# A change to a kernel

A Trainium2 kernel in Tile. Each change is traced through the code before it is run; then its result is given, and at the end why.

## The inputs

From the reference program:

~~~python
D_MODEL = 1024
BATCH = 1
SEQ = 256
DEPTH = 2
MIX_A = D_MODEL // 2
RET_HEADS = 4
RET_HEAD_DIM = (D_MODEL - MIX_A) // RET_HEADS
RET_WIDTH = RET_HEADS * RET_HEAD_DIM
IN_COLS = 2 * MIX_A + 4 * RET_WIDTH
CONV_WIDTH = 31
RET_CHUNK = 128
ROPE_BASE = 10000.0
S5_GROUP = 16
S5_GROUPS = D_MODEL // S5_GROUP
S5_STATE = 64
D_FF = 4 * D_MODEL
N_EVEN = (DEPTH + 1) // 2
N_ODD = DEPTH // 2
EPS = 1e-6
DEPTH_2 = 1
MEM_LEN = 256
GLA_HEADS = 4
GLA_DK = 64
GLA_DV = 128
GLA_RANK = 16
GLA_TAU = 16.0
GLA_CHUNK = 64
GLA_QK = GLA_HEADS * GLA_DK
GLA_V = GLA_HEADS * GLA_DV
FOX_HEADS = 4
FOX_HD = 128
FOX_W = FOX_HEADS * FOX_HD
FOX_BLOCK = 128
MEM_HEADS = 4
MEM_HD = 128
MEM_W = MEM_HEADS * MEM_HD
N_BRANCH = 3
BRANCH_W = 512
D_FF_2 = -(-8 * D_MODEL // (3 * 256)) * 256
IN_SIZES = (GLA_QK, GLA_QK, GLA_V, GLA_V, GLA_RANK,
            FOX_W, FOX_W, FOX_W, FOX_HEADS,
            MEM_W,
            N_BRANCH * D_MODEL)
IN_WIDTH = sum(IN_SIZES)
def setup_inputs(seed=0):
    out = dict(first_inputs(seed))
    for name, value in second_inputs(seed + 1).items():
        if name != "x":
            out[name + "_2"] = value
    return out
def setup_inputs(seed=0):
    import zlib
    import numpy as np
    out = dict(_drawn_inputs(seed))
    spreads = {}
    factors = {'conv_b': 8.0,
     'cln_g': 5.587,
     'cln_b': 8.0,
     's5_lam_re': 64.0,
     'g_mix_2': 3.464,
     'b_gla_a_2': 3.838,
     'g_gla_out_2': 8.0,
     'b_fox_f_2': 5.384,
     'g_fox_q_2': 8.0,
     'g_fox_k_2': 23.315,
     'g_mem_2': 8.0,
     'g_mem_q_2': 8.0,
     'g_mem_k_2': 8.0,
     'b_gate_2': 2.913,
     'g_ffn_2': 11.907}
    for name, (base, spread) in spreads.items():
        noise = np.random.default_rng([zlib.crc32(name.encode()), seed]).standard_normal(out[name].shape)
        drawn = base * np.exp(spread * noise) if base else spread * noise
        out[name] = jnp.asarray(drawn.astype(out[name].dtype))
    for name, factor in factors.items():
        out[name] = (out[name] * factor).astype(out[name].dtype)
    return out
~~~

## The kernel

This version passes the check below. Parts that the changes do not touch are left out, as marked.

~~~python
import math
from contextlib import ExitStack, contextmanager
import numpy as np
import concourse.bass as bass
from concourse import mybir
F32 = mybir.dt.float32
F32R = mybir.dt.float32r
U8 = mybir.dt.uint8
I32 = mybir.dt.int32
AF = mybir.ActivationFunctionType
ALU = mybir.AluOpType
MT = bass.MemoryType
T = 256
# ... lines 14 to 30 left out
    fox = np.zeros((128, 1), np.float32)
# ... lines 32 to 64 left out
    bc = []
# ... lines 66 to 74 left out
def constants():
# ... lines 76 to 84 left out
    G = np.exp(lg[:, None, None] * dist) * 128 ** -0.5
    G = G.reshape(4, 2, 128, T).transpose(2, 0, 1, 3).reshape(128, 2048)
    ident = np.eye(128)
# ... lines 88 to 92 left out
    const = np.concatenate([ident, cosT, sinT, G, scan, causal, sel.reshape(128, 512)], 1).astype(np.float32)
    s, c = np.arange(128)[:, None], np.arange(128)[None, :]
# ... lines 95 to 104 stand in the diff
    def sb(self, shape, dt=F32, tag=None):
# ... lines 106 to 113 stand in the diff
        w = self.wr.tile([128, 2048], F32, name=self.name("w"), tag="w")[:, :kn * n].rearrange("p (k n) -> p k n", n=n)
        self.nc.sync.dma_start(w, src)
        return w
    def split(self, w, kn, n):
        hi = self.wh.tile([128, 2048], F32R, name=self.name("hi"), tag="hi")[:, :kn * n].rearrange("p (k n) -> p k n", n=n)
        lo = self.wh.tile([128, 2048], F32R, name=self.name("lo"), tag="lo")[:, :kn * n].rearrange("p (k n) -> p k n", n=n)
        self.nc.scalar.activation(hi, w, AF.Copy)
        self.nc.vector.tensor_tensor(lo, w, hi.bitcast(F32), op=ALU.subtract)
        return hi, lo
    def piece(self, name, j, k0=0, kn=8, n=256):
        src = self.I[name][j][:, k0:k0 + kn, :]
        return self.split(self.load(src, kn, n), kn, n)
    def hilo(self, hi, lo, h):
        self.nc.scalar.activation(hi, h, AF.Copy)
        self.nc.vector.tensor_tensor(lo, h, hi.bitcast(F32), op=ALU.subtract)
    def mm3(self, ps, sh, sl, mh, ml, start, stop):
        mm = self.nc.tensor.matmul
        mm(ps, sh, mh, start=start, stop=False, skip_group_check=True)
        mm(ps, sh, ml, start=False, stop=False, skip_group_check=True)
        mm(ps, sl, mh, start=False, stop=stop, skip_group_check=True)
    def lin(self, ps, W, act, ks, start=True, stop=True, cols=(0, 1)):
        for n, (k, ka) in enumerate(ks):
            for ci, c in enumerate(cols):
                s = slice(c * 128, c * 128 + 128)
                self.mm3(ps[:, ci], W[0][:, k, s], W[1][:, k, s], act[0][:, ka], act[1][:, ka],
                         start and n == 0 and ci == 0, stop and n == len(ks) - 1 and ci == len(cols) - 1)
    def lin_tok(self, ps, W, act):
        for k in range(8):
            for c in range(2):
                s = slice(c * 128, c * 128 + 128)
                self.mm3(ps[:, c], act[0][:, k, s], act[1][:, k, s], W[0][:, k], W[1][:, k],
                         k == 0 and c == 0, k == 7 and c == 1)
    def rsqrt(self, r, ms):
        nc = self.nc
        shape = list(r.shape)
# ... lines 149 to 155 left out
    def rms(self, x):
        nc = self.nc
        acc = None
        for i in range(4):
            sq = self.sb([128, 2, T])
            nc.scalar.activation(sq, x[:, 2 * i:2 * i + 2], AF.Square)
            if acc is not None:
                nc.vector.tensor_tensor(sq, sq, acc, op=ALU.add)
            acc = sq
        ps = self.ps()
        for c in range(2):
            nc.tensor.matmul(ps[:, :T], self.inv1024, acc[:, c], start=c == 0, stop=c == 1)
        r = self.sb([128, T])
        self.rsqrt(r, ps[:, :T])
        return r
    def col(self, name, i=0, n=1):
        a = VEC[name][0] + i
        return self.vec[:, a:a + n]
    def normed(self, x, r, g, shift=None):
        nc = self.nc
        hh, hl = self.sb([128, 8, T], F32R, "h"), self.sb([128, 8, T], F32R, "h")
        for c in range(8):
            h = self.sb([128, T])
            nc.vector.scalar_tensor_tensor(h, x[:, c], g[:, c:c + 1], r, op0=ALU.mult, op1=ALU.mult)
            if shift is None:
                self.hilo(hh[:, c], hl[:, c], h)
            else:
                nc.scalar.activation(hh[:, c], h, AF.Identity, bias=shift[:, c:c + 1])
                nc.vector.scalar_tensor_tensor(hl[:, c], h, shift[:, c:c + 1], hh[:, c].bitcast(F32), op0=ALU.add, op1=ALU.subtract)
        return hh, hl
    def dump(self, name, ap):
        if name in self.dbg:
            self.nc.sync.dma_start(self.dbg[name], ap)
    def setup(self):
# ... lines 190 to 192 left out
        self.ident = self.keep([128, 128], "ident")
# ... lines 194 to 207 left out
        self.crep = self.keep([128, 8, 32], "crep")
        nc.vector.tensor_scalar_mul(self.crep, a[:, :, None].to_broadcast([128, 8, 32]), 0.5)
# ... lines 210 to 216 stand in the diff
            for q in range(4):
                nc.tensor.matmul(ps[32 * q:32 * q + 32], self.crep[:, k], w[:, 512 * q:512 * q + 512], start=k == 0, stop=k == 7,
                                 tile_position=(0, 32 * q))
            yield
        t = self.sb([128, 512])
        nc.vector.transpose(t, ps)
        nc.vector.tensor_tensor(self.mod[l][:, 16 * grp:16 * grp + 16], t.rearrange("p (c i) -> p c i", i=32)[:, :, 0],
                                self.col("ada_b", 48 * l + 16 * grp, 16), op=ALU.add)
        yield
    def modv(self, l, which):
        return self.mod[l][:, 8 * which:8 * which + 8]
    def modg(self, l, which, norm):
        g = self.keep([128, 8], self.name("modg"))
        self.nc.vector.scalar_tensor_tensor(g, self.modv(l, which), 1.0, self.col("norm_g", 16 * l + 8 * norm, 8),
                                            op0=ALU.add, op1=ALU.mult)
        return g
    def residual(self, x, j, ps, gate):
        for c in range(2):
            n = 2 * j + c
            self.nc.vector.scalar_tensor_tensor(x[:, n], ps[:, c], gate[:, n:n + 1], x[:, n], op0=ALU.mult, op1=ALU.add)
    @contextmanager
    def phase(self, **bufs):
        old = dict(self.pools)
        with ExitStack() as es:
            for t, b in bufs.items():
# ... lines 242 to 251 stand in the diff
        nc.gpsimd.memset(apad[:, :, 271:288], 0.0)
        cw = self.sb([128, 124])
# ... lines 254 to 261 stand in the diff
        acc = self.sb([128, 4, T])
# ... lines 263 to 266 left out
        def conv(n):
            for _ in range(n):
                if not taps:
                    return
                tau, ch = taps.pop(0)
                w = cw[:, 31 * ch + tau:31 * ch + tau + 1]
                src = apad[:, ch, tau:tau + T]
                if tau == 0:
# ... lines 275 to 290 stand in the diff
                nc.vector.tensor_tensor(t1, ps, bc(cst[:, 0], slice(0, 128)), op=ALU.mult)
                nc.vector.tensor_tensor(t2[lo], ps[hi], bc(cst[:, 1], hi), op=ALU.mult)
                nc.vector.tensor_tensor(t2[hi], ps[lo], bc(cst[:, 1], lo), op=ALU.mult)
                nc.vector.tensor_tensor(dst[:, 2 * j:2 * j + 2], t1, t2, op=ALU.add)
                conv(16)
            qk.append(dst)
        q, k = qk
# ... lines 298 to 327 stand in the diff
            nc.vector.tensor_tensor(r, r, po, op=ALU.mult)
            nc.vector.tensor_tensor(r, r, gs, op=ALU.mult)
# ... lines 330 to 335 stand in the diff
        xc = acc
        nc.vector.tensor_tensor(xc, acc, mu[:, None, :].to_broadcast([128, 4, T]), op=ALU.subtract)
        var = self.ps()[:, :T]
        for ch in range(4):
# ... lines 340 to 347 left out
        for ch in range(4):
            z, t = self.sb([128, T]), self.sb([128, T])
            nc.vector.tensor_tensor(z, xc[:, ch], r, op=ALU.mult)
            nc.vector.tensor_scalar(z, z, cg[:, ch:ch + 1], cg[:, 4 + ch:5 + ch], op0=ALU.mult, op1=ALU.add)
            nc.scalar.activation(t, z, AF.Tanh)
            nc.vector.scalar_tensor_tensor(t, t, 1.0, z, op0=ALU.add, op1=ALU.mult)
# ... lines 354 to 365 stand in the diff
            hid[q] = hh, hl
            for j in range(4):
                ps = self.pair()
                self.lin(ps, self.piece(f"fc1_{l}", 4 * q + j), h, K8)
                r = self.sb([128, 2, T])
# ... lines 371 to 383 stand in the diff
                fc1(q + 1)
            fc2(q)
    def tiny(self, shape=(128, 64), dt=F32):
        self.nt = getattr(self, "nt", 0) + 1
        return self.prep.tile(list(shape), dt, name=f"tiny{self.nt}")
    def cmul(self, eng, o, a, b, t):
        tt = eng.tensor_tensor
        tt(t[0], a[0], b[0], op=ALU.mult)
        tt(t[1], a[1], b[1], op=ALU.mult)
        tt(o[0], t[0], t[1], op=ALU.subtract)
        tt(t[0], a[0], b[1], op=ALU.mult)
        tt(t[1], a[1], b[0], op=ALU.mult)
        tt(o[1], t[0], t[1], op=ALU.add)
    def exp_exact(self, out, z):
# ... lines 398 to 407 left out
        for k in (720, 120, 24, 6, 2, 1):
# ... lines 409 to 429 stand in the diff
        v.tensor_tensor(z, lr, dt, op=ALU.mult)
        self.exp_exact(mag, z)
        yield
# ... lines 433 to 437 left out
        c2 = float(np.float32(2 * math.pi - c1))
# ... lines 439 to 464 stand in the diff
        v.reciprocal(den, den)
        v.tensor_tensor(n, nr, lr, op=ALU.mult)
        v.tensor_tensor(a, ni, li, op=ALU.mult)
        v.tensor_tensor(n, n, a, op=ALU.add)
        v.tensor_tensor(f[0], n, den, op=ALU.mult)
        v.tensor_tensor(n, ni, lr, op=ALU.mult)
# ... lines 471 to 537 stand in the diff
            Bb = [work([128, 4, 16], f"Bb{k}") for k in range(2)]
            Bx = [work([128, 4, 4, 16], f"Bx{k}") for k in range(2)]
            tb = [work([128, 4, 16], f"tb{k}") for k in range(2)]
            self.cmul(nc.gpsimd, Bb, B, [f[k][:, g, None].to_broadcast([128, 4, 16]) for k in range(2)], tb)
            for k in range(2):
# ... lines 543 to 551 stand in the diff
                    nc.tensor.matmul(o[:, 0:128], Bx[k][:, e, 0:2].rearrange("p d c -> p (d c)"), Vf[:, e, k], start=k == 0, stop=k == 1,
# ... lines 553 to 556 left out
            if i % 8 == 0:
                Ks = work([128, 8, 144], "Ks")
            nc.scalar.copy(Ks[:, i % 8], pk[:, 0:144])
            if i % 8 == 7:
                Kd = self.Kd[i // 8].rearrange("(i e) c l -> e c i l", e=4)
                for e in range(4):
                    r0 = 32 * e
                    nc.sync.dma_start(Kd[e, :, :, 128:240], Ks[r0:r0 + 16, :, 0:112])
# ... lines 565 to 583 stand in the diff
            for s4 in range(2):
# ... lines 585 to 588 left out
                src = ps.rearrange("p (s i c) -> p s i c", s=4, i=8)
                if s4:
                    v.tensor_copy(o, src)
# ... lines 592 to 597 stand in the diff
                nc.tensor.transpose(ps[:, 128 * i:128 * i + 128], H2[:, 4 * i4 + i].rearrange("p s c -> p (s c)"), self.ident)
            o = U[:, 4 * i4:4 * i4 + 4].rearrange("p i x -> p (i x)")
            o2 = Ur[:, 4 * i4:4 * i4 + 4].rearrange("p i e j -> p (i e) j")[:, :, ::-1]
# ... lines 601 to 618 stand in the diff
            for s in range(8):
                nc.sync.dma_start(Mt[16 * s:16 * s + 16].rearrange("c i e n -> c (i e) n"),
# ... lines 621 to 675 left out
            if ip % 4 == 3:
                ih = ip // 4
                for t2 in range(2):
                    po = self.ps().rearrange("p (t e j) -> p t e j", t=4, e=4)
                    for t in range(4):
# ... lines 681 to 704 stand in the diff
            h = self.sb([128, T])
            self.nc.vector.scalar_tensor_tensor(h, x[:, c], g[:, c:c + 1], r, op0=ALU.mult, op1=ALU.mult)
            self.nc.scalar.activation(u[:, c % 2, :, c // 2], h.rearrange("p (j s) -> p s j", s=8), AF.Identity, bias=shift[:, c:c + 1])
        return u
# ... lines 709 to 719 left out
            nc.vector.scalar_tensor_tensor(dst[:, 2 * n:2 * n + 2], ps, g, r, op0=ALU.mult, op1=ALU.mult)
# ... lines 721 to 727 stand in the diff
        return r
# ... lines 729 to 735 left out
    def softmax_out(self, po, L, v, hd, qb, nk):
# ... lines 737 to 742 left out
        pt = self.ps()[:, :128 * nk]
# ... lines 744 to 746 left out
        nc.scalar.copy(p, pt)
        for b in range(nk):
# ... lines 749 to 755 stand in the diff
        self.heads(mk, "w_mkv", (0, 1), h, self.col("g_mem_k"))
        self.tok(mv, "w_mkv", (2, 3), h)
        return mk, mv
    def block2(self, x, h, mk, mv):
        nc, v = self.nc, self.nc.vector
        tt = v.tensor_tensor
        K8 = [(k, k) for k in range(8)]
# ... lines 763 to 780 left out
        ps = self.ps()[:, :T]
        W = self.piece("w_small", 0, n=128)
# ... lines 783 to 792 left out
        for b in range(2):
            nc.tensor.transpose(pc[:, 4 * b:4 * b + 4], cum[:, 128 * b:128 * b + 128], self.ident[0:4, 0:4])
        cq = self.sb([128, 2, 4])
# ... lines 796 to 802 stand in the diff
            nc.scalar.activation(la[:, c], pa[:, c], AF.Identity, bias=self.col("b_gla_a", c))
# ... lines 804 to 809 left out
# ... lines 810 to 815 stand in the diff
        v.scalar_tensor_tensor(qi, ps, 0.125, ep, op0=ALU.mult, op1=ALU.mult)
        ps = self.pair()
        self.lin(ps, self.piece("w_in2", 1), h, K8)
        tt(ki, ps, en, op=ALU.mult)
        tt(ko, ps, eo, op=ALU.mult)
# ... lines 821 to 838 left out
        nc.scalar.copy(kt, pT)
        S = self.sb([128, 2, 3, T])
# ... lines 841 to 847 stand in the diff
                    d, e = slice(64 * a, 64 * a + 64), slice(128 * a, 128 * a + 128)
# ... lines 849 to 853 left out
        for c in range(2):
            pg = self.pair()
            self.lin(pg, self.piece("w_in2", 4 + c), h, K8)
            t, gs = self.sb([128, 2, T]), self.sb([128, 2, T])
# ... lines 858 to 864 stand in the diff
                for b in range(2):
                    nc.tensor.matmul(po[:, a, 128 * b:128 * b + 128], gv[:, b, vs], P[:, a, c, b], start=a == 0 and b == 0, stop=False, skip_group_check=True)
                for n in range(1, 4):
                    ts = slice(64 * n, 64 * n + 64)
                    nc.tensor.matmul(po[:, a, ts], S[:, c, n - 1, 128 * a:128 * a + 128], qi[:, c, ts], start=False,
                                     stop=a == 1 and n == 3, skip_group_check=True)
            r = self.headnorm(po)
            for a in range(2):
# ... lines 873 to 884 stand in the diff
# ... lines 885 to 889 left out
                    v.scalar_tensor_tensor(L, pl, cq[:, qb, hd:hd + 1], causal[:, T - nk:], op0=ALU.add, op1=ALU.add)
                    self.softmax_out(po[:, a, 128 * qb:128 * qb + 128], L, fv, hd, qb, qb + 1)
# ... lines 892 to 901 stand in the diff
                    pl = self.ps()[:, :T]
                    nc.tensor.matmul(pl, mq[:, hd, 128 * qb:128 * qb + 128], mk[:, hd], start=True, stop=True)
                    L = self.sb([128, T])
                    nc.scalar.copy(L, pl)
                    self.softmax_out(po[:, a, 128 * qb:128 * qb + 128], L, mv, hd, qb, 2)
# ... lines 907 to 912 stand in the diff
                ps = self.pair()
                self.lin(ps, self.piece("w_in2", 14 + 4 * i + j), h, K8)
# ... lines 915 to 920 stand in the diff
                W = self.piece("w_br", i * 2 + j, kn=4, n=512)
# ... lines 922 to 930 left out
        for j in range(4):
            ps = self.pair()
            self.lin(ps, self.piece("w_out2", j), (mh, ml), K8)
            v.scalar_tensor_tensor(x[:, 2 * j:2 * j + 2], ps, 0.5, x[:, 2 * j:2 * j + 2], op0=ALU.mult, op1=ALU.add)
# ... lines 935 to 941 stand in the diff
            j0, nj = parts[q]
# ... lines 943 to 949 stand in the diff
                nc.scalar.activation(t, pg, AF.Tanh, scale=0.5)
                v.scalar_tensor_tensor(t, t, 1.0, pg, op0=ALU.add, op1=ALU.mult)
# ... lines 952 to 966 left out
    def build(self, stop=None):
        nc = self.nc
        with ExitStack() as es:
# ... lines 970 to 1010 stand in the diff
                for c in range(8):
# ... lines 1012 to 1022 stand in the diff
# ... lines 1023 to 1026 left out
    I = {n[3:-5]: nc.dram_tensor(n, a.shape, mybir.dt.from_np(a.dtype), kind="ExternalInput").ap() for n, a in arrays.items()}
# ... lines 1028 to 1033 left out
~~~

## The check

Each version is built for the chip and then run in the instruction-level simulator with its race detector on. The run must end, and the outputs must be finite and agree with the reference within bounds. A version can fail by a data race, a semaphore race, a deadlock, NaN or inf, wrong values, a read of memory that it has not written, or a refusal by the build. The simulator fills memory that was never written with NaN and refuses most reads of bytes that still belong to an earlier tile. Tile gives a tile its slot at its first write; tiles of one tag take their slots in the order in which the code first writes them, while other ready work may be reordered; a deadlock over slots is found when the kernel is built.

## Change 1, to the kernel above

~~~diff
--- before.py
+++ after.py
@@ -95,10 +95,23 @@
     gm = ((s // 64 == c // 64) & (s <= c)).astype(np.float32)
     return {"const": np.ascontiguousarray(const), "gmask": gm}
 C_ID, C_COS, C_SIN, C_G, C_SCAN, C_CAUSAL, C_SEL = 0, 128, 384, 640, 2688, 2944, 3200
+class Fill:
+    def __init__(self, *gens):
+        self.gens = list(gens)
+    def step(self, n=1):
+        while n and self.gens:
+            try:
+                next(self.gens[0])
+                n -= 1
+            except StopIteration:
+                self.gens.pop(0)
+    def drain(self):
+        self.step(1 << 30)
 class K:
     def __init__(self, tc, I, out, dbg):
         self.tc, self.nc, self.I, self.out, self.dbg = tc, tc.nc, I, out, dbg or {}
         self.n = 0
+        self.mark = lambda label: None
     def name(self, p):
         self.n += 1
         return f"{p}{self.n}"
@@ -106,8 +119,8 @@
         n = int(np.prod(shape[1:])) * (1 if dt == U8 else 4)
         tag = tag or ("s8" if n > 4096 else "s4" if n > 2048 else "s2" if n > 1024 else "s1" if n > 256 else "s0")
         return self.pools[tag].tile(shape, dt, name=self.name(tag), tag=tag)
-    def ps(self, shape=(128, 512)):
-        return self.psum.tile(list(shape), F32, name=self.name("ps"), tag="ps")
+    def ps(self, tag="at"):
+        return self.psum[tag].tile([128, 512], F32, name=self.name(tag), tag=tag)
     def keep(self, shape, name, dt=F32):
         return self.cpool.tile(shape, dt, name=name)
     def load(self, src, kn, n):
@@ -210,7 +223,7 @@
         self.mod = [self.keep([128, 48], f"mod{l}") for l in range(2)]
     def ada(self, l, grp):
         nc = self.nc
-        ps = self.ps()
+        ps = self.ps("f")
         for k in range(8):
             w = self.wr.tile([128, 2048], F32, name=self.name("w"), tag="w")
             nc.sync.dma_start(w, self.I["ada"][l, grp, k])
@@ -242,10 +255,14 @@
                 self.pools[t] = es.enter_context(self.tc.tile_pool(name=self.name("phase"), bufs=b))
             yield
         self.pools = old
-    def pair(self):
-        return self.ps().rearrange("p (c t) -> p c t", c=2)
+    def pair(self, tag="mm"):
+        return self.ps(tag).rearrange("p (c t) -> p c t", c=2)
     def mixer0(self, x, h, fill):
         nc = self.nc
+        piece = self.piece
+        def step_piece(*a):
+            fill.step(self.rate)
+            return piece(*a)
         K8 = [(k, k) for k in range(8)]
         apad = self.sb([128, 4, 288])
         nc.gpsimd.memset(apad[:, :, 0:15], 0.0)
@@ -254,8 +271,8 @@
         nc.vector.tensor_scalar_mul(cw, self.col("conv_w", 0, 124), 0.5)
         for j in range(2):
             pv, pg = self.pair(), self.pair()
-            self.lin(pv, self.piece("w_in", j), h, K8)
-            self.lin(pg, self.piece("w_in", 2 + j), h, K8)
+            self.lin(pv, step_piece("w_in", j), h, K8)
+            self.lin(pg, step_piece("w_in", 2 + j), h, K8)
             t = self.sb([128, 2, T])
             nc.scalar.activation(t, pg, AF.Tanh, scale=0.5)
             nc.vector.scalar_tensor_tensor(apad[:, 2 * j:2 * j + 2, 15:271], t, 1.0, pv, op0=ALU.add, op1=ALU.mult)
@@ -275,16 +292,15 @@
                     nc.vector.tensor_scalar(acc[:, ch], src, w, self.col("conv_b", ch), op0=ALU.mult, op1=ALU.add)
                 else:
                     nc.vector.scalar_tensor_tensor(acc[:, ch], src, w, acc[:, ch], op0=ALU.mult, op1=ALU.add)
+        self.mark("m0.ret")
         cst = self.sb([128, 2, T])
         nc.sync.dma_start(cst, self.I["const"][:, C_COS:C_COS + 512].rearrange("p (a t) -> p a t", a=2))
-        G = self.sb([128, 4, 2, T])
-        nc.sync.dma_start(G, self.I["const"][:, C_G:C_G + 2048].rearrange("p (h m t) -> p h m t", h=4, m=2))
         qk = []
         for s in range(2):
             dst = self.sb([128, 4, T])
             for j in range(2):
                 ps = self.pair()
-                self.lin(ps, self.piece("w_in", 4 + 2 * s + j), h, K8)
+                self.lin(ps, step_piece("w_in", 4 + 2 * s + j), h, K8)
                 t1, t2 = self.sb([128, 2, T]), self.sb([128, 2, T])
                 bc = lambda a, p: a[p][:, None, :].to_broadcast([len(range(*p.indices(128))), 2, T])
                 lo, hi = slice(0, 64), slice(64, 128)
@@ -298,30 +314,32 @@
         v = self.sb([128, 2, 512])
         for j in range(2):
             ps = self.pair()
-            self.lin_tok(ps, self.piece("w_in", 8 + j), h)
+            self.lin_tok(ps, step_piece("w_in", 8 + j), h)
             nc.scalar.copy(v[:, :, 256 * j:256 * j + 256], ps)
             conv(16)
         ch_, cl_ = self.sb([128, 8, T], F32R), self.sb([128, 8, T], F32R)
         for j in range(2):
+            G = self.sb([128, 2, 2, T])
+            nc.sync.dma_start(G, self.I["const"][:, C_G + 1024 * j:C_G + 1024 * j + 1024].rearrange("p (h m t) -> p h m t", h=2, m=2))
             pg = self.pair()
-            self.lin(pg, self.piece("w_in", 10 + j), h, K8)
+            self.lin(pg, step_piece("w_in", 10 + j), h, K8)
             t, gs = self.sb([128, 2, T]), self.sb([128, 2, T])
             nc.scalar.activation(t, pg, AF.Tanh, scale=0.5)
             nc.scalar.mul(gs, pg, 0.5)
             nc.vector.scalar_tensor_tensor(gs, t, 1.0, gs, op0=ALU.add, op1=ALU.mult)
-            po = self.pair()
+            po = self.pair("at")
             for c in range(2):
                 hd = 2 * j + c
-                pS = self.pair()
+                pS = self.pair("at")
                 for m in range(2):
                     nc.tensor.matmul(pS[:, m], k[:, hd, 128 * m:128 * m + 128], q[:, hd], start=True, stop=True)
                 p = self.sb([128, 2, T])
-                nc.vector.tensor_tensor(p, pS, G[:, hd], op=ALU.mult)
+                nc.vector.tensor_tensor(p, pS, G[:, c], op=ALU.mult)
                 for m in range(2):
                     nc.tensor.matmul(po[:, c], v[:, m, 128 * hd:128 * hd + 128], p[:, m], start=m == 0, stop=m == 1)
             sq = self.sb([128, 2, T])
             nc.scalar.activation(sq, po, AF.Square)
-            pm = self.pair()
+            pm = self.pair("at")
             nc.tensor.matmul(pm, self.inv128, sq, start=True, stop=True)
             r = self.sb([128, 2, T])
             self.rsqrt(r, pm)
@@ -330,6 +348,7 @@
             self.hilo(ch_[:, 4 + 2 * j:6 + 2 * j], cl_[:, 4 + 2 * j:6 + 2 * j], r)
             conv(16)
         conv(1000)
+        self.mark("m0.ln")
         mu = self.ps()[:, :T]
         for ch in range(4):
             nc.tensor.matmul(mu, self.inv512, acc[:, ch], start=ch == 0, stop=ch == 3)
@@ -354,12 +373,12 @@
             self.hilo(ch_[:, ch], cl_[:, ch], t)
         for j in range(4):
             ps = self.pair()
-            self.lin(ps, self.piece("w_out", j), (ch_, cl_), [(k, k) for k in (4, 5, 6, 7, 0, 1, 2, 3)])
+            self.lin(ps, step_piece("w_out", j), (ch_, cl_), [(k, k) for k in (4, 5, 6, 7, 0, 1, 2, 3)])
             self.residual(x, j, ps, self.modv(0, 2))
     def ffn(self, x, h, l, fill):
         nc = self.nc
         K8 = [(k, k) for k in range(8)]
-        acc = [self.pair() for _ in range(4)]
+        acc = [self.pair("at") for _ in range(4)]
         hid = {}
         def fc1(q):
             hh, hl = self.sb([128, 8, T], F32R), self.sb([128, 8, T], F32R)
@@ -371,13 +390,13 @@
                 nc.scalar.activation(r, ps, AF.Relu)
                 nc.vector.tensor_tensor(r, r, r, op=ALU.mult)
                 self.hilo(hh[:, 2 * j:2 * j + 2], hl[:, 2 * j:2 * j + 2], r)
-                next(fill, None)
+                fill.step(self.rate)
         def fc2(q):
             for j in range(4):
                 self.lin(acc[j], self.piece(f"fc2_{l}", j, 8 * q), hid[q], K8, start=q == 0, stop=q == 3)
                 if q == 3:
                     self.residual(x, j, acc[j], self.modv(l, 5))
-                next(fill, None)
+                fill.step(self.rate)
         fc1(0)
         for q in range(4):
             if q < 3:
@@ -409,21 +428,31 @@
             v.scalar_tensor_tensor(p, p, 1.0 / k, r, op0=ALU.add, op1=ALU.mult)
         v.tensor_scalar(sc, n, 8388608.0, 1065353216.0, op0=ALU.mult, op1=ALU.add)
         v.scalar_tensor_tensor(out, p, 1.0, sc.bitcast(F32), op0=ALU.add, op1=ALU.mult)
-    def s5_prep(self, eng):
+    def powers(self, PW, u, n, t):
+        nc, v = self.nc, self.nc.vector
+        nc.gpsimd.memset(PW[0][:, 0], 1.0)
+        nc.gpsimd.memset(PW[1][:, 0], 0.0)
+        for k in range(2):
+            nc.scalar.copy(PW[k][:, 1], u[k])
+        m = 1
+        while m < n:
+            bc = [PW[k][:, m:m + 1].to_broadcast([128, m, 64]) for k in range(2)]
+            self.cmul(v, [PW[k][:, m + 1:2 * m + 1] for k in range(2)], [PW[k][:, 1:m + 1] for k in range(2)], bc, [t[k][:, :m] for k in range(2)])
+            m *= 2
+    def s5_prep(self, ev, ew):
         nc, I, v = self.nc, self.I, self.nc.vector
         dram = lambda shape, n: self.dram.tile(list(shape), F32, name=n)
         self.Wd = [dram([128, 4, 256], f"Wd{i}") for i in range(16)]
         self.Vd = [dram([128, 4, 256], f"Vd{i}") for i in range(16)]
         self.Kd = [dram([32, 16, 240], f"Kd{i}") for i in range(2)]
-        self.Ed = dram([128, 2, 64, 32], "Ed")
-        Qd = dram([2, 8, 64, 128], "Qd")
+        self.Ed = [dram([128, 2, 16, 32], f"Ed{i}") for i in range(4)]
+        work = lambda shape, tag: self.prep.tile(shape, F32, name=self.name(tag), tag=tag)
         lr, li, ls = self.tiny(), self.tiny(), self.tiny()
         nc.sync.dma_start(lr, I["lam_re"])
         nc.sync.dma_start(li, I["lam_im"])
         for d in range(2):
             src = I["lstep"][d]
             nc.sync.dma_start(ls[64 * d:64 * d + 64], bass.AP(tensor=src.tensor, offset=src.offset, ap=[[0, 64], [1, 64]]))
-        work = lambda shape, tag: self.prep.tile(shape, F32, name=self.name(tag), tag=tag)
         v.tensor_scalar_min(lr, lr, -1e-4)
         dt, mag, z, th, n, a = (self.tiny() for _ in range(6))
         self.exp_exact(dt, ls)
@@ -439,26 +468,21 @@
         for cc in (c1, c2, 2 * math.pi - c1 - c2):
             v.scalar_tensor_tensor(th, n, -cc, th, op0=ALU.mult, op1=ALU.add)
         v.tensor_scalar(th, th, -3.1415925, 3.1415925, op0=ALU.max, op1=ALU.min)
-        u = [self.tiny(), self.tiny()]
+        u, ab = [self.tiny(), self.tiny()], [self.tiny(), self.tiny()]
         hp = self.tiny([128, 1])
         v.memset(hp, math.pi / 2)
         nc.scalar.activation(u[1], th, AF.Sin)
         nc.scalar.activation(a, th, AF.Abs)
         nc.scalar.activation(u[0], a, AF.Sin, scale=-1.0, bias=hp[:, 0:1])
-        PW = [self.tiny([128, 9, 64]) for _ in range(2)]
-        t = [work([128, 8, 64], "tv0"), work([128, 8, 64], "tv1")]
-        nc.gpsimd.memset(PW[0][:, 0], 1.0)
-        nc.gpsimd.memset(PW[1][:, 0], 0.0)
         for k in range(2):
-            v.tensor_tensor(PW[k][:, 1], mag, u[k], op=ALU.mult)
-        for m in (1, 2, 4):
-            bc = [PW[k][:, m:m + 1].to_broadcast([128, m, 64]) for k in range(2)]
-            self.cmul(v, [PW[k][:, m + 1:2 * m + 1] for k in range(2)], [PW[k][:, 1:m + 1] for k in range(2)], bc, [t[k][:, :m] for k in range(2)])
+            v.tensor_tensor(ab[k], mag, u[k], op=ALU.mult)
+        PW = [work([128, 9, 64], w) for w in ("V", "W")]
+        t = [work([128, 8, 64], "tw0"), work([128, 8, 64], "tw1")]
+        self.powers(PW, ab, 8, t)
         yield
-        den, f = self.tiny(), [self.tiny(), self.tiny()]
-        nr = self.tiny()
-        v.tensor_scalar_sub(nr, PW[0][:, 1], 1.0)
-        ni = PW[1][:, 1]
+        den, f, nr = self.tiny(), [self.tiny(), self.tiny()], self.tiny()
+        v.tensor_scalar_sub(nr, ab[0], 1.0)
+        ni = ab[1]
         v.tensor_tensor(den, lr, lr, op=ALU.mult)
         v.tensor_tensor(n, li, li, op=ALU.mult)
         v.tensor_tensor(den, den, n, op=ALU.add)
@@ -471,67 +495,51 @@
         v.tensor_tensor(a, nr, li, op=ALU.mult)
         v.tensor_tensor(n, n, a, op=ALU.subtract)
         v.tensor_tensor(f[1], n, den, op=ALU.mult)
-        q0 = [work([128, 8, 64], f"qw{k}") for k in range(2)]
+        q0 = [work([128, 8, 64], f"tv{k}") for k in range(2)]
         bc = [f[k][:, None, :].to_broadcast([128, 8, 64]) for k in range(2)]
         self.cmul(v, q0, [PW[k][:, 0:8] for k in range(2)], bc, t)
+        Q, PV = ([self.tiny([128, 8, 64]) for _ in range(2)] for _ in range(2))
         for k in range(2):
-            q = work([128, 8, 64], "bw0")
-            nc.scalar.copy(q[64:128], q0[k][64:128])
-            nc.scalar.copy(q[0:64], q0[k][0:64, ::-1])
-            ps = self.ps()
-            for b in range(4):
-                nc.tensor.transpose(ps[:, 128 * b:128 * b + 128], q[:, 2 * b:2 * b + 2].rearrange("p s g -> p (s g)"), self.ident)
-            qs = work([128, 4, 128], "bw1")
-            nc.scalar.copy(qs.rearrange("p b x -> p (b x)"), ps)
-            nc.sync.dma_start(Qd[k].rearrange("(b s) g x -> (s g) b x", s=2), qs)
-        yield
-        PV = [self.tiny([128, 8, 64]) for _ in range(2)]
-        for k in range(2):
+            nc.scalar.copy(Q[k][0:64], q0[k][0:64, ::-1])
+            nc.scalar.copy(Q[k][64:128], q0[k][64:128])
             nc.scalar.copy(PV[k][0:64], PW[k][0:64, 1:9])
             nc.scalar.copy(PV[k][64:128], PW[k][64:128, 8:0:-1])
         yield
-        ph = []
-        for m in range(8):
-            if m >= 3:
-                ph.append(u)
+        for m in range(3):
             w = [self.tiny(), self.tiny()]
             self.cmul(v, w, u, u, [den, nr])
             u = w
-        for b in range(4):
-            g = slice(16 * b, 16 * b + 16)
-            E = work([128, 2, 16, 32], ("V", "W")[b % 2])
-            nc.gpsimd.memset(E[:, 0, :, 0], 1.0)
-            nc.gpsimd.memset(E[:, 1, :, 0], 0.0)
-            for k in range(2):
-                v.tensor_copy(E[:, k, :, 1], ph[0][k][:, g])
-            for n in range(1, 5):
-                m = 1 << n
-                te = [work([128, 16, 16], f"tv{k}") for k in range(2)]
-                self.cmul(eng, [E[:, k, :, m:2 * m] for k in range(2)], [E[:, k, :, 0:m] for k in range(2)],
-                          [ph[n][k][:, g, None].to_broadcast([128, 16, m]) for k in range(2)], [te[k][:, :, :m] for k in range(2)])
-            nc.sync.dma_start(self.Ed[:, :, g], E)
-            yield
+        e8 = [work([128, 9, 64], w) for w in ("Ks", "Wt")]
+        self.powers(e8, u, 8, t)
+        e4 = [work([128, 5, 64], f"tv{k}") for k in range(2)]
+        self.powers(e4, [e8[k][:, 8] for k in range(2)], 4, t)
         v.tensor_tensor(mag, mag, mag, op=ALU.mult)
         v.tensor_tensor(mag, mag, mag, op=ALU.mult)
         self.rho = self.keep([128, 64], "rho")
         v.tensor_tensor(self.rho, mag, mag, op=ALU.mult)
+        yield
+        for b in range(4):
+            g = slice(16 * b, 16 * b + 16)
+            E = work([128, 2, 16, 4, 8], ("V", "W")[b % 2])
+            te = [work([128, 16, 4, 8], f"tw{k}") for k in range(2)]
+            hi = [e4[k][:, 0:4, g].rearrange("p a g -> p g a")[:, :, :, None].to_broadcast([128, 16, 4, 8]) for k in range(2)]
+            lo = [e8[k][:, 0:8, g].rearrange("p a g -> p g a")[:, :, None, :].to_broadcast([128, 16, 4, 8]) for k in range(2)]
+            self.cmul(v, [E[:, 0], E[:, 1]], hi, lo, te)
+            nc.sync.dma_start(self.Ed[b].rearrange("p k g j -> p (k g j)"), E.rearrange("p k g a b -> p (k g a b)"))
+            yield
+        fl = lambda a: a.rearrange("p g t c -> p g (t c)")
         for i in range(16):
             g = slice(4 * i, 4 * i + 4)
-            V = work([128, 4, 2, 8, 16], "V")
-            tv = [work([128, 4, 8, 16], f"tv{k}") for k in range(2)]
             bc = self.prep.tile([128, 4, 4, 16], F32, name=self.name("bc"), tag="bc", bufs=2)
             nc.sync.dma_start(bc.rearrange("p a g c -> p (a g c)"), I["bc"][:, i].rearrange("p a n -> p (a n)"))
             B, C = (bc[:, 0], bc[:, 2]), (bc[:, 1], bc[:, 3])
-            cb = [C[k][:, :, None, :].to_broadcast([128, 4, 8, 16]) for k in range(2)]
-            pb = [PV[k][:, :, g].rearrange("p t g -> p g t")[:, :, :, None].to_broadcast([128, 4, 8, 16]) for k in range(2)]
-            tt = eng.tensor_tensor
-            tt(tv[0], cb[0], pb[0], op=ALU.mult)
-            tt(tv[1], cb[1], pb[1], op=ALU.mult)
-            tt(V[:, :, 0], tv[0], tv[1], op=ALU.subtract)
-            tt(tv[0], cb[1], pb[0], op=ALU.mult)
-            tt(tv[1], cb[0], pb[1], op=ALU.mult)
-            fl = lambda a: a.rearrange("p g t c -> p g (t c)")
-            v.scalar_tensor_tensor(fl(V[:, :, 1]), fl(tv[0]), -1.0, fl(tv[1]), op0=ALU.mult, op1=ALU.subtract)
+            ob = [4, 8, 16]
+            over = lambda x: [x[k][:, :, None, :].to_broadcast([128, 4, 8, 16]) for k in range(2)]
+            pw = lambda x: [x[k][:, :, g].rearrange("p t g -> p g t")[:, :, :, None].to_broadcast([128, 4, 8, 16]) for k in range(2)]
+            V = work([128, 4, 2, 8, 16], "V")
+            tv = [work([128, 4, 8, 16], f"tv{k}") for k in range(2)]
+            self.cmul(ev, [V[:, :, 0], V[:, :, 1]], over(C), pw(PV), tv)
+            nc.scalar.mul(fl(V[:, :, 1]), fl(V[:, :, 1]), -1.0)
             Vf = V.rearrange("p g r t c -> p g r (t c)")
             nc.sync.dma_start(self.Vd[i].rearrange("p g n -> p (g n)"), V.rearrange("p g r t c -> p (g r t c)"))
             yield
@@ -543,9 +551,9 @@
                 nc.gpsimd.memset(Bx[k], 0.0)
                 nc.gpsimd.tensor_copy(Bx[k][0:64, :, 0], Bb[k][0:64])
                 nc.gpsimd.tensor_copy(Bx[k][64:128, :, 1], Bb[k][64:128])
-                for n in (2, 3):
-                    nc.gpsimd.tensor_scalar_mul(Bx[k][:, :, n], Bb[k], 1.0 - 2.0 * k)
-            pk = self.ps()
+                for m in (2, 3):
+                    nc.gpsimd.tensor_scalar_mul(Bx[k][:, :, m], Bb[k], 1.0 - 2.0 * k)
+            pk = self.ps("f")
             for e in range(4):
                 o = pk[32 * e:32 * e + 32]
                 for k in range(2):
@@ -565,19 +573,18 @@
                     nc.sync.dma_start(Kd[e, :, :, 0:112], Ks[r0 + 16:r0 + 32, :, 16:128])
                     nc.sync.dma_start(Kd[e, :, :, 112:128], Ks[r0:r0 + 16, :, 128:144])
             yield
-            qw = [work([128, 4, 128], f"qw{k}") for k in range(2)]
-            bw = [work([128, 4, 128], f"bw{k}") for k in range(2)]
+            Wn = work([128, 2, 4, 8, 16], "W")
+            tw = [work([128, 4, 8, 16], f"tw{k}") for k in range(2)]
+            self.cmul(ew, [Wn[:, 0], Wn[:, 1]], over(B), pw(Q), tw)
+            W = work([128, 4, 2, 128], "Wt")
             for k in range(2):
-                src = Qd[k, :, g]
-                nc.sync.dma_start(qw[k], bass.AP(tensor=src.tensor, offset=src.offset, ap=[[8192, 8], [0, 16], [1, 512]]))
-                src = I["bw_" + ("re", "im")[k]][:, 512 * i:512 * i + 512]
-                nc.sync.dma_start(bw[k], bass.AP(tensor=src.tensor, offset=src.offset, ap=[[0, 8], [8192, 16], [1, 512]]))
-            W = work([128, 4, 2, 128], "W")
-            tw = [work([128, 4, 128], f"tv{k}") for k in range(2)]
-            self.cmul(eng, [W[:, :, 0], W[:, :, 1]], qw, bw, tw)
+                pt = self.ps("f")
+                for e in range(4):
+                    nc.tensor.transpose(pt[:, 128 * e:128 * e + 128], Wn[:, k, e].rearrange("p s c -> p (s c)"), self.ident)
+                nc.scalar.copy(W[:, :, k], pt.rearrange("p (e x) -> p e x", e=4))
             nc.sync.dma_start(self.Wd[i].rearrange("p g n -> p (g n)"), W.rearrange("p g r x -> p (g r x)"))
             yield
-    def s5(self, x, u, l=1):
+    def s5(self, x, u, fill, l=1):
         nc, v = self.nc, self.nc.vector
         H2 = self.sb([128, 16, 8, 16])
         for ih in range(2):
@@ -592,6 +599,7 @@
                 else:
                     nc.scalar.copy(o, src)
         U, Ur = self.sb([128, 16, 128]), self.sb([128, 16, 4, 32])
+        fill.step(1)
         for i4 in range(4):
             ps = self.ps()
             for i in range(4):
@@ -601,18 +609,18 @@
             v.tensor_copy(o, ps)
             nc.scalar.copy(o2, ps.rearrange("p (x j) -> p x j", j=32))
         Y = self.sb([128, 8, 16, 16])
-        y = self.sb([128, 8, T])
-        yv = y.rearrange("p (e h) (j t) -> p h e t j", h=2, t=8)
         zh, zl = self.sb([128, 8, T], F32R, "h"), self.sb([128, 8, T], F32R, "h")
+        self.mark("s5.loop")
         for ip in range(8):
-            Wt = self.wr.tile([128, 2, 4, 2, 2, 64], F32, name=self.name("w"), tag="w")
-            Vt = self.wr.tile([128, 2, 4, 2, 128], F32, name=self.name("w"), tag="w")
-            Mt = self.sb([128, 2, 4, 128])
-            Et = self.sb([128, 2, 8, 32])
-            dm = self.sb([128, 8, 32])
+            tab = lambda shape, tag: self.tabs.tile(shape, F32, name=self.name(tag), tag=tag)
+            Wt = tab([128, 2, 4, 2, 2, 64], "Wt")
+            Vt = tab([128, 2, 4, 2, 128], "Vt")
+            Mt = tab([128, 2, 4, 128], "Mt")
+            Et = tab([128, 2, 8, 32], "Et")
+            dm = tab([128, 8, 32], "dm")
             for i in range(2):
                 nc.sync.dma_start(Wt[:, i].rearrange("p e r d q -> p (e r d q)"), self.Wd[2 * ip + i].rearrange("p g n -> p (g n)"))
-            nc.sync.dma_start(Et, self.Ed[:, :, 8 * ip:8 * ip + 8])
+            nc.sync.dma_start(Et, self.Ed[ip // 2][:, :, 8 * (ip % 2):8 * (ip % 2) + 8])
             nc.gpsimd.memset(dm[:, :, 0], 0.0)
             nc.gpsimd.tensor_copy(dm[:, :, 1:], self.rho[:, 8 * ip:8 * ip + 8, None].to_broadcast([128, 8, 31]))
             src = self.Kd[ip // 4][8 * (ip % 4):8 * (ip % 4) + 8]
@@ -681,24 +689,28 @@
                         src = Y[:, 4 * t2 + t, 8 * ih:8 * ih + 8].rearrange("p i c -> p (i c)")
                         nc.tensor.transpose(po[:, t].rearrange("p e j -> p (e j)"), src, self.ident)
                     for e in range(4):
-                        ts = slice(4 * t2, 4 * t2 + 4)
-                        v.scalar_tensor_tensor(yv[:, ih, e, ts], u[:, ih, ts, e], self.col("s5_d", 2 * e + ih), po[:, :, e], op0=ALU.mult, op1=ALU.add)
+                        ut = u[:, ih, 4 * t2:4 * t2 + 4, e]
+                        v.scalar_tensor_tensor(ut, ut, self.col("s5_d", 2 * e + ih), po[:, :, e], op0=ALU.mult, op1=ALU.add)
+                nc.scalar.activation(u[:, ih], u[:, ih], AF.Gelu_apprx_tanh)
                 for e in range(4):
-                    ch = 2 * e + ih
-                    nc.scalar.activation(y[:, ch], y[:, ch], AF.Gelu_apprx_tanh)
-                    self.hilo(zh[:, ch], zl[:, ch], y[:, ch])
-        self.dump("z", y)
+                    self.hilo(zh[:, 2 * e + ih].rearrange("p (t j) -> p t j", t=8), zl[:, 2 * e + ih].rearrange("p (t j) -> p t j", t=8), u[:, ih, :, e])
+            fill.step(1)
+        self.mark("glu")
         hg = self.keep([128, 8], "hgate")
         v.tensor_scalar_mul(hg, self.modv(l, 2), 0.5)
         ks = [(k, k) for k in (0, 2, 4, 6, 1, 3, 5, 7)]
         for j in range(4):
-            pa, pb = self.pair(), self.pair()
+            pa, pb = self.pair(), self.pair("f")
             self.lin(pa, self.piece("glu_a", j), (zh, zl), ks)
             self.lin(pb, self.piece("glu_b", j), (zh, zl), ks)
             t = self.sb([128, 2, T])
             nc.scalar.activation(t, pb, AF.Tanh, scale=0.5)
             v.scalar_tensor_tensor(t, t, 1.0, pa, op0=ALU.add, op1=ALU.mult)
-            self.residual(x, j, t, hg)
+            for c in range(2):
+                n = 2 * j + c
+                xv = x[:, n].rearrange("p (j t) -> p t j", t=8)
+                v.scalar_tensor_tensor(xv, t[:, c].rearrange("p (t j) -> p t j", t=8), hg[:, n:n + 1], xv, op0=ALU.mult, op1=ALU.add)
+            fill.step(1)
     def modulated(self, x, r, g, shift):
         u = self.sb([128, 2, 8, 4, 32])
         for c in (0, 2, 4, 6, 1, 3, 5, 7):
@@ -721,7 +733,7 @@
     def headnorm(self, ps):
         sq = self.sb([128, 2, T])
         self.nc.scalar.activation(sq, ps, AF.Square)
-        pm = self.pair()
+        pm = self.pair("at")
         self.nc.tensor.matmul(pm, self.inv128, sq, start=True, stop=True)
         r = self.sb([128, 2, T])
         self.rsqrt(r, pm)
@@ -749,7 +761,7 @@
             nc.tensor.matmul(po, v[:, b, 128 * hd:128 * hd + 128], p[:, 128 * b:128 * b + 128], start=b == 0, stop=b == nk - 1)
     def memory(self):
         nc = self.nc
-        mk, mv = self.sb([128, 4, T]), self.sb([128, 2, 512])
+        mk, mv = self.keep([128, 4, T], "mk"), self.keep([128, 2, 512], "mv")
         m = self.sb([128, 8, T])
         nc.sync.dma_start(m, self.I["mem"])
         h = self.normed(m, self.rms(m), self.col("g_mem", 0, 8))
@@ -796,7 +808,7 @@
         nc.scalar.copy(cq, pc[:, 0:8].rearrange("p (b h) -> p b h", b=2))
         ncum = self.sb([4, T])
         v.tensor_scalar_mul(ncum, cum, -1.0)
-        pa = self.pair()
+        pa = self.pair("at")
         la, cm, ep, en, eo, qi = (self.sb([128, 2, T], tag="l2") for _ in range(6))
         for c in range(2):
             nc.tensor.matmul(pa[:, c], wa2[:, 128 * c:128 * c + 128], ga1, start=True, stop=True)
@@ -810,6 +822,7 @@
         c64 = cm.rearrange("p c (n t) -> p (c n) t", t=64)
         tt(eo.rearrange("p c (n t) -> p (c n) t", t=64), c64[:, :, 63:64].to_broadcast([128, 8, 64]), c64, op=ALU.subtract)
         nc.scalar.activation(eo, eo, AF.Exp)
+        self.mark("b2.gla")
         ki, ko = en, eo
         ps = self.pair()
         self.lin(ps, self.piece("w_in2", 0), h, K8)
@@ -841,7 +854,7 @@
         nc.gpsimd.memset(S, 0.0)
         for n in range(3):
             rows = slice(64 * (n % 2), 64 * (n % 2) + 64)
-            pC = self.pair()
+            pC = self.pair("at")
             for c in range(2):
                 nc.tensor.matmul(pC[:, c], kt[rows, c, n // 2], gv[rows, n // 2, 256 * c:256 * c + 256], start=True, stop=True)
                 for a in range(2):
@@ -858,7 +871,7 @@
             nc.scalar.activation(t, pg, AF.Tanh, scale=0.5)
             nc.scalar.mul(gs, pg, 0.5)
             v.scalar_tensor_tensor(gs, t, 1.0, gs, op0=ALU.add, op1=ALU.mult)
-            po = self.pair()
+            po = self.pair("at")
             for a in range(2):
                 hd = 2 * c + a
                 vs = slice(128 * hd, 128 * hd + 128)
@@ -873,12 +886,13 @@
                 v.scalar_tensor_tensor(r[:, a], po[:, a], self.col("g_gla_out", 2 * c + a), r[:, a], op0=ALU.mult, op1=ALU.mult)
             tt(r, r, gs, op=ALU.mult)
             self.hilo(ys[0][0][:, 2 * c:2 * c + 2], ys[0][1][:, 2 * c:2 * c + 2], r)
+        self.mark("b2.fox")
         fq, fk, fv = self.sb([128, 4, T]), self.sb([128, 4, T]), self.sb([128, 2, 512])
         self.heads(fq, "w_in2", (6, 7), h, gq[:, 0:1])
         self.heads(fk, "w_in2", (8, 9), h, self.col("g_fox_k"))
         self.tok(fv, "w_in2", (10, 11), h)
         for c in range(2):
-            po = self.pair()
+            po = self.pair("at")
             for a in range(2):
                 hd = 2 * c + a
                 for qb in range(2):
@@ -892,10 +906,11 @@
             o = self.sb([128, 2, T])
             v.tensor_copy(o, po)
             self.hilo(ys[1][0][:, 2 * c:2 * c + 2], ys[1][1][:, 2 * c:2 * c + 2], o)
+        self.mark("b2.cross")
         mq = self.sb([128, 4, T])
         self.heads(mq, "w_in2", (12, 13), h, gq[:, 1:2])
         for c in range(2):
-            po = self.pair()
+            po = self.pair("at")
             for a in range(2):
                 hd = 2 * c + a
                 for qb in range(2):
@@ -907,6 +922,7 @@
             o = self.sb([128, 2, T])
             v.tensor_copy(o, po)
             self.hilo(ys[2][0][:, 2 * c:2 * c + 2], ys[2][1][:, 2 * c:2 * c + 2], o)
+        self.mark("b2.gates")
         gates = [self.sb([128, 8, T]) for _ in range(3)]
         for i in range(3):
             for j in range(4):
@@ -915,6 +931,7 @@
                 for c in range(2):
                     n = 2 * j + c
                     nc.scalar.activation(gates[i][:, n], ps[:, c], AF.Tanh, scale=0.5, bias=hb[:, 8 * i + n:8 * i + n + 1])
+        self.mark("b2.branch")
         mh, ml = self.sb([128, 8, T], F32R, "h"), self.sb([128, 8, T], F32R, "h")
         for n, i in enumerate((0, 1, 2)):
             for j in range(2):
@@ -935,7 +952,7 @@
     def swiglu(self, x, h):
         nc, v = self.nc, self.nc.vector
         K8 = [(k, k) for k in range(8)]
-        acc = [self.pair() for _ in range(4)]
+        acc = [self.pair("at") for _ in range(4)]
         hid = {}
         parts = ((0, 4), (4, 4), (8, 3))
         def up(q):
@@ -943,7 +960,7 @@
             hh, hl = self.sb([128, 8, T], F32R), self.sb([128, 8, T], F32R)
             hid[q] = hh, hl
             for j in range(nj):
-                pg, pu = self.pair(), self.pair()
+                pg, pu = self.pair(), self.pair("f")
                 self.lin(pg, self.piece("w_gate", j0 + j), h, K8)
                 self.lin(pu, self.piece("w_up", j0 + j), h, K8)
                 t = self.sb([128, 2, T])
@@ -970,41 +987,54 @@
             pool = lambda n, b, **kw: es.enter_context(self.tc.tile_pool(name=n, bufs=b, **kw))
             self.cpool = pool("const", 1)
             self.wr, self.wh = pool("wr", 3), pool("wh", 2)
-            self.psum = pool("psum", 8, space=MT.PSUM)
-            self.pools = {t: pool(t, b) for t, b in (("h", 2), ("s2", 9), ("s1", 7), ("s0", 8))}
+            self.psum = {t: pool("ps" + t, b, space=MT.PSUM) for t, b in (("mm", 2), ("at", 4), ("f", 2))}
+            self.pools = {t: pool(t, b) for t, b in (("h", 2), ("s2", 7), ("s1", 7), ("s0", 8))}
             self.dram = pool("dram", 1, space=MT.DRAM)
-            nofill = iter(())
+            self.rate = 2
             self.setup()
             x = self.keep([128, 8, T], "x")
             nc.sync.dma_start(x, self.I["x"])
             with self.tc.tile_pool(name="prep", bufs=1) as self.prep:
-                prep = self.s5_prep(nc.vector)
-                with self.phase(s8=4, s4=4):
-                    r = self.rms(x)
-                    for _ in self.ada(0, 0):
-                        pass
-                    h = self.normed(x, r, self.modg(0, 1, 0), self.modv(0, 0))
-                    for g in (1, 2):
-                        for _ in self.ada(0, g):
-                            pass
-                    self.mixer0(x, h, nofill)
+                prep = self.s5_prep(nc.gpsimd, nc.vector)
+                with self.phase(s8=3, s4=5):
+                    self.mark("mem+ada0")
+                    ada = Fill(self.ada(0, 0))
+                    ada.step(4)
+                    mk, mv = self.memory()
+                    ada.drain()
+                    self.mark("norm0")
+                    h = self.normed(x, self.rms(x), self.modg(0, 1, 0), self.modv(0, 0))
+                    self.mark("mixer0")
+                    ada = Fill(self.ada(0, 1), self.ada(0, 2))
+                    self.mixer0(x, h, ada)
+                    ada.drain()
                     self.dump("x1", x)
                 with self.phase(s8=4):
+                    self.mark("norm0f")
                     h = self.normed(x, self.rms(x), self.modg(0, 4, 1), self.modv(0, 3))
-                    self.ffn(x, h, 0, nofill)
+                    self.mark("ffn0")
+                    fill = Fill(prep, self.ada(1, 0))
+                    self.ffn(x, h, 0, fill)
+                    self.mark("drain0")
+                    fill.drain()
                     self.dump("x2", x)
-                for g in range(3):
-                    for _ in self.ada(1, g):
-                        pass
-                for _ in prep:
-                    pass
-            with self.phase(s8=6, s4=2):
-                u = self.modulated(x, self.rms(x), self.modg(1, 1, 0), self.modv(1, 0))
-                self.s5(x, u)
+            with self.phase(s8=4):
+                with self.tc.tile_pool(name="tabs", bufs=2) as self.tabs:
+                    self.mark("norm1")
+                    ada = Fill(self.ada(1, 1))
+                    u = self.modulated(x, self.rms(x), self.modg(1, 1, 0), self.modv(1, 0))
+                    self.mark("s5")
+                    self.s5(x, u, ada)
+                    ada.drain()
                 self.dump("x3", x)
+            self.rate = 1
             with self.phase(s8=4):
+                self.mark("norm1f")
                 h = self.normed(x, self.rms(x), self.modg(1, 4, 1), self.modv(1, 3))
-                self.ffn(x, h, 1, nofill)
+                self.mark("ffn1")
+                ada = Fill(self.ada(1, 2))
+                self.ffn(x, h, 1, ada)
+                self.mark("normf")
                 self.dump("x4", x)
                 r = self.rms(x)
                 g = self.col("norm_f", 0, 8)
@@ -1012,11 +1042,14 @@
                     nc.vector.scalar_tensor_tensor(x[:, c], x[:, c], g[:, c:c + 1], r, op0=ALU.mult, op1=ALU.mult)
                 self.dump("x5", x)
             with self.phase(s8=4, s4=12, l2=6):
-                mk, mv = self.memory()
+                self.mark("norm2")
                 h = self.normed(x, self.rms(x), self.col("g_mix", 0, 8))
+                self.mark("block2")
                 self.block2(x, h, mk, mv)
             with self.phase(s8=4):
+                self.mark("norm2f")
                 h = self.normed(x, self.rms(x), self.col("g_ffn", 0, 8))
+                self.mark("swiglu")
                 self.swiglu(x, h)
 def kernel(**inputs):
     import concourse.bacc as bacc
~~~

### Trace

1. The hunks in order.
 - `Fill`: runs generators in order, `step(n)` and `drain()`. `mark` is a no-op lambda.
 - `ps(tag="at")`, `pair(tag="mm")`: PSUM splits from one pool of 8 into mm 2, at 4, f 2.
 - `ada`: its accumulator moves to tag f.
 - `mixer0`: `step_piece` advances the fill. `G` becomes two s4 tiles instead of one s8 tile.
 - `ffn`, `swiglu`: `acc` on at, `pu` on f, `fill.step(self.rate)`.
 - `s5_prep`: new `powers`; `Ed` is four DRAM tiles; `Qd`, `qw`, `bw` are gone; W is built by PE transposes; tags V, W, Ks, Wt, tv, tw are shared.
 - `s5`: pool `tabs` with bufs=2, `u` updated in place, tokens kept in (t j) order until the residual, `fill.step(1)`.
 - `memory`: `mk` and `mv` become const tiles, built early.
 - `build`: s2 9→7, new phase sizes, and the `ada` groups placed in fills.

2. PSUM tags. In `ffn`, `acc` takes all 4 at banks, `fc1` uses mm, and `prep` or `ada` uses f. `fc1` and `fc2` ask for no further at tile. In `swiglu`, `pg` is on mm and `pu` on f, with no fill running. In `mixer0`, at carries `po`, `pS`, `pS`, `pm`, which is exactly 4, with `mu` and `var` afterwards. `ada` holds one f bank across its yields, and `mixer0` uses no f elsewhere. In the glu part `pb` is on f; whether an `ada` is then half done is counted in step 6. 2+4+2 = 8 banks, the number the Trainium skill's page on PSUM gives.

3. s8 and s4 slots. In `mixer0` the s8 tiles are `apad` (4·288·4 = 4608 bytes), `ch_` and `cl_`: three for s8=3, the `m` of `memory` having been read before them. The s4 tiles are `acc`, q, k, v and G(j=0): five for s4=5. G(j=1) waits for the last `p = pS*G[:, c]` of j=0, which depends on nothing later, so no cycle. In `s5` the s8 tiles are `u`, `H2`, `U`, `Ur`, `Y` against s8=4. `Y` is the fifth, and `H2` is last read by the transposes into `U`, so its slot returns. The old `y` is gone.

4. `s5_prep` arithmetic. `powers(PW, ab, 8, t)` with m = 1, 2, 4 fills entries 2, 3..4, 5..8. The three squarings give u^8. `e8[b]` is (u^8)^b and `e4` is built from `e8[8]` = u^64, n=4, m = 1, 2, in a 5-entry tile. E at 8a+b is (u^8)^(8a+b), which is what the doubling loop gave. `Ed[ip // 2][:, :, 8*(ip % 2)...]` for ip=0 reads groups 0..7, for ip=3 reads 24..31, for ip=7 reads 56..63: right. V's imaginary half is a0·b1 + a1·b0, then negated in place before the DMA and the matmul that read it. `Wn[:, k, e]` holds (s c) per x, and its transpose is [(s c), x], the old layout of W. That `bc` carries the same raw B as `bw_re` and `bw_im` rests on host lines left out.

5. Tag reuse in prep at bufs=1. PW sits in V and W, and its last read is the `PV` copies, before `E` is written. `e8` sits in Ks and Wt and `e4` in tv, all read last by the fourth E; `Ks`, `Wt` and `tv` of the i loop come later. `t` in tw is last used by `powers(e4...)`. Each slot's release precedes the next first write. `pt` is on f and goes to SBUF by `nc.scalar.copy`; GpSimd gets no PSUM operand (`ev` works on `bc`, `PV`, `tv`).

6. Which `ada` group writes which modulation columns? The write is `self.mod[l][:, 16 * grp:16 * grp + 16]`; the read is `self.mod[l][:, 8 * which:8 * which + 8]`. So group 0 gives which 0 and 1, group 1 gives 2 and 3, group 2 gives 4 and 5. One `ada` has 8 yields after matmuls and a ninth after the add.
 - Layer 0: group 0 is drained before norm0 (which 0, 1). `modv(0, 2)` is read in the `w_out` loop. The fill has by then had at least 12 calls at rate 2, 24 steps, and group 1 needs 9. Groups 1 and 2 are drained before `modg(0, 4, 1)`. Closed.
 - Layer 1, group 0: `Fill(prep, self.ada(1, 0))` is drained at drain0, before `modg(1, 1, 0)`. Closed.
 - Layer 1, group 1: `s5` steps once before the `U` loop and once per ip, 1+8 = 9, so the add is issued before `hg` reads `modv(1, 2)`. It also means no `ada` bank is still accumulating on f during glu.
 - Layer 1, group 2: followed next.

7. After `s5` the code reads
 `h = self.normed(x, self.rms(x), self.modg(1, 4, 1), self.modv(1, 3))`
 and only then `ada = Fill(self.ada(1, 2))`, `self.ffn(x, h, 1, ada)`. `modv(1, 3)` is columns 24:32, group 1, written. `modg(1, 4, 1)` reads `self.modv(1, 4)`, columns 32:40 of `mod[1]`, which belong to group 2. Does anything write those earlier? The removed loop `for g in range(3): for _ in self.ada(1, g)` did. Now the fills hold (1,0) and (1,1), and (1,2) starts only inside `ffn`. The creation line `self.mod = [self.keep([128, 48], f"mod{l}") ...]` is followed at once by `def ada`, with no memset, and const tiles share no slot with an earlier tile.

8. Could the scheduler put group 2's write first? The tile's accesses are tracked in code order, so the read precedes the write and the later write waits on the read. The read gets columns never written on every schedule. They are NaN in the simulator. `scalar_tensor_tensor(g, modv, 1.0, norm_g, add, mult)` makes all 8 columns of g NaN, then every channel of `h`, the ffn accumulators and `x`.

9. The other use, `modv(1, 5)` at q == 3 of `ffn`, comes after at least 9 steps: `fc1(0)` alone gives 4, `fc1(1)` 4, `fc2(0)` 4 at rate 1. That one is fine.

10. `s5` in place. `ut` is read and written by one instruction with equal patterns. `H2` and `U` took their data before. Gelu runs on `u[:, ih]` after all eight (t2, e) updates. `zh` is in (t j) order, and the residual reads `x` as (j t)->p t j: consistent.

11. Space. Const grows by 8192 bytes (`mk`, `mv`), s2 falls by 4096. The first phase falls by 4096 and prep shrinks by 8 tiny tiles (2048) and 512 of work tiles, so that peak falls. The block2 phase grows by 4096, to 96256 + 94208 + 8192 = 198656 bytes plus the old const tiles. The old first phase was 197632 plus the temporaries of `exp_exact` plus the same const. The two lie near each other, and the temporaries and const are partly left out, so the build fitting is likely but not shown.

12. Weighing. The certain fault is the read of `mod[1][:, 32:40]` ahead of `ada(1, 2)`, met on every schedule. At root it is a read of bytes no instruction has written. Since `mod[1]` is partly written and belongs to no earlier tile, it is not refused as another tile's bytes; its effect is the NaN fill entering `g` and all that follows. Forecast: non-finite values on the way, at the norm before the second ffn. The alternative name is an unwritten read; the space total is the lesser risk.

Verdict before the run: it produces NaN or inf (chance of passing: 3 in 100).

### Result

The version read memory that it had not written, or went out of bounds.

~~~text
RuntimeError: Attempt to read data for sbuf tensor mod1_108 (id: 17) accessed memory that's uninitialized
~~~

## Trying a fix

Step 7 found it. The tensor in the message, `mod1_108`, is `mod[1]`; the uninitialized bytes are columns 32:40. Group 2 must be written before `modg(1, 4, 1)`. The fill drained at drain0 supplies that and, unlike the one in `s5`, leaves glu's `pb` both f banks.

~~~diff
--- before.py
+++ after.py
@@ -1014,5 +1014,5 @@
                     h = self.normed(x, self.rms(x), self.modg(0, 4, 1), self.modv(0, 3))
                     self.mark("ffn0")
-                    fill = Fill(prep, self.ada(1, 0))
+                    fill = Fill(prep, self.ada(1, 0), self.ada(1, 2))
                     self.ffn(x, h, 0, fill)
                     self.mark("drain0")
@@ -1033,6 +1033,5 @@
                 h = self.normed(x, self.rms(x), self.modg(1, 4, 1), self.modv(1, 3))
                 self.mark("ffn1")
-                ada = Fill(self.ada(1, 2))
-                self.ffn(x, h, 1, ada)
+                self.ffn(x, h, 1, Fill())
                 self.mark("normf")
                 self.dump("x4", x)
~~~

`fill.drain()` finishes groups 0 and 2 before layer 1 starts, and the nine steps in `s5` finish group 1. Generators in one `Fill` run one after another, so the f count stays as it was, and no tile or pool grows. An empty `Fill` returns from `step` at once. What may remain is a fault that the stopped run hid: the later ffn, `block2` with its 198656 bytes plus const, or a race in the reordered `s5`. Chance of passing: 77 in 100.

The patched version passed the check.

The run confirms that the read now finds group 2's columns, and nothing the first failure hid showed; the patched version was not run on a chip. The patch cures the fault. It gives up group 2's fill inside `ffn(x, h, 1, ...)`. The 64 steps of `ffn0` meet at least 56 yields of `prep` and 9 of `ada(1, 0)`, so `drain0` issues group 2. The fill drained after `s5` is another place.

## Why change 1 failed

The deciding rule is the simulator's refusal of a read of bytes that no instruction has written; the message shows it. Tile keeps program order between conflicting accesses to the tile, so a write that the code places later cannot supply an earlier read. The removed `for g in range(3)` loop had written all 48 columns of the layer before any reader.

On a chip (not run) the instruction would take whatever SBUF held there as the second norm's scale, so the values would be wrong. That follows from the code.

The trace in hindsight. The cause was right, the way of failing was not: the run stopped at the read, before any NaN was reported. Steps 6 and 7 decided it.

Step 12, "its effect is the NaN fill entering `g`", is false: the simulator refused the read. Step 8's spread of NaN through `h` and `x` was likewise never reached.

Step 11, "512 of work tiles", is false: the work tags total the same, and the 512 is the old `PW` and `PV` (8704) against `Q` and `PV` (8192). Its "197632" counts `hp` as 256 bytes and each s0 slot as 256, where the largest s0 tile, `gmask`, has 128; without `hp` the tiles give 196352.

The first result already settled that the build fits. Step 4 left the layout of `bc` to host lines not printed; the patched version leaves it unchanged and passed, so the check bears it out within its bounds.

To carry over. When work is moved from an up-front loop into generators stepped inside later phases, map each generator's written columns to every reader and check that the code issues the write before the first one, by a drain or by enough steps. Where a column has no earlier writer, expect the simulator to refuse the read itself.
